# A change to a kernel

A Trainium2 kernel in raw Bass. Each change is traced through the code before it is run; then its result is given, and at the end why.

## The inputs

From the reference program:

~~~python
D_MODEL = 1024
BATCH = 1
SEQ = 256
DEPTH = 2
DEC_BATCH = 8
DEC_SEQ = 4
PAST_LEN = 256
PAGE_SIZE = 128
HEAD_DIM = 64
N_HEADS_A = D_MODEL // HEAD_DIM
MOBA_BLOCK = 256
MOBA_TOPK = 3
MOBA_QCHUNK = 128
DIL_GROUPS = ((128, 1), (512, 4), (2048, 16))
N_GROUPS_B = len(DIL_GROUPS)
N_HEADS_B = D_MODEL // (2 * HEAD_DIM)
W_MAX = max(w for w, _ in DIL_GROUPS)
ROT_DIM = HEAD_DIM // 4
ROPE_THETA = 500000.0
ATTN_SCALE = HEAD_DIM ** -0.5
D_FF = 2816
N_EXPERTS = 8
TOP_K = 2
D_FF_EXPERT = 3584
MOE_BLOCK = 128
N_A_LAYERS = DEPTH // 2
N_B_LAYERS = DEPTH - N_A_LAYERS
N_DENSE = (DEPTH + 1) // 2
N_MOE = DEPTH // 2
RMS_EPS = 1e-6
kernel_name = 'yoco_moba_dilated_moe_step'
~~~

The reference program's inputs, by name, type and shape:

~~~text
x_prompt: float32 [1, 256, 1024]
x_sample: float32 [8, 4, 1024]
cache_a_k: float32 [1, 20, 128, 16, 64]
cache_a_v: float32 [1, 20, 128, 16, 64]
cache_b_k: float32 [8, 256, 8, 64]
cache_b_v: float32 [8, 256, 8, 64]
page_table: int32 [8, 2]
norm_attn_a: float32 [1, 1024]
w_qkv_a: float32 [1, 1024, 3072]
qnorm_a: float32 [1, 64]
knorm_a: float32 [1, 64]
w_o_a: float32 [1, 1024, 1024]
norm_kv_b: float32 [1024]
w_kv_b: float32 [1024, 1024]
knorm_b: float32 [64]
norm_attn_b: float32 [1, 1024]
w_q_b: float32 [1, 1024, 1536]
qnorm_b: float32 [1, 64]
w_o_b: float32 [1, 512, 1024]
norm_ffn: float32 [2, 1024]
w_gu_dense: float32 [1, 1024, 5632]
w_down_dense: float32 [1, 2816, 1024]
w_router: float32 [1, 1024, 8]
w_gu_moe: float32 [1, 8, 1024, 7168]
w_down_moe: float32 [1, 8, 3584, 1024]
~~~

## The kernel

This version passes the check below. Parts that the changes do not touch are left out, as marked.

~~~python
import concourse.bass as bass
from concourse import mybir
from contextlib import ExitStack
F32 = mybir.dt.float32
F32R = mybir.dt.float32r
I32 = mybir.dt.int32
ALU = mybir.AluOpType
ACT = mybir.ActivationFunctionType
AXX = mybir.AxisListType.X
AXXY = mybir.AxisListType.XY
P = 128
D = 1024
KD = D // P
SEQ = 256
NSEQ, QLEN = 8, 4
# ... lines 16 to 18 left out
PAGE = 128
NPHYS = 20
DH = 64
HA, HB, GB = 16, 8, 3
FF = 2816
KF = FF // P
NE = 8
FE = 3584
KE = FE // P
SCALE = DH ** -0.5
EPS = 1e-6
NEG = -1e30
TB = [(0, P), (P, P), (2 * P, NSAMP)]
PIECE = 2048
RAW = 6
RING = 12
SPL = 3
QKV_P, WO_P, GU_P, DN_P, KV_P, QB_P, WOB_P = 12, 4, 22, 16, 4, 6, 2
PRE = QKV_P + WO_P + GU_P + DN_P + KV_P + QB_P + WOB_P
CAP, NG = 96, 3
HALF_W = (512, 384)
EXP_GU = 32
DN_CHUNKS = [2] * 12 + [1] * 4
EXP_DN = len(DN_CHUNKS)
PER = EXP_GU + EXP_DN
# ... lines 44 to 49 stand in the diff
                  ("ones", P), ("slots", P), ("expert", NE * 3), ("over", 2 * NE * 2), ("row0", 3 * NE), ("extra", NE), ("fold", NE),
                  ("g_attn_a", KD), ("g_ffn0", KD), ("g_kv", KD), ("g_attn_b", KD), ("g_ffn1", KD),
                  ("qn_a", 1), ("kn_a", 1), ("qn_b", 1), ("kn_b", 1), ("eps", 1)):
    CONST[_name] = (_at, _at + _n)
    _at += _n
NCONST = _at
MASK_A = 384 + 2 * NSAMP
REGION = 98176
MASK_B = GB * 384 + 2 * GB * T
NBLK = NE + OVER
P_, S_ = "p", "s"
PARTNER = [*range(8, 16), *range(0, 8), *range(16, 32)]
UNITS_A = [(P_, 0), (S_, 0), (P_, 1), (S_, 1), (P_, 2), (S_, 2), (P_, 3), (P_, 4), (P_, 5), (S_, 3), (P_, 6), (P_, 7)]
UNITS_B = [(P_, 0), (S_, 0), (P_, 1), (S_, 1), (P_, 2), (P_, 3)]
def unit_jobs(units):
    jobs, of = [], []
    for kind, i in units:
        of.append(list(range(len(jobs), len(jobs) + (2 if kind == P_ else 1))))
        jobs += [(kind, 2 * i), (kind, 2 * i + 1)] if kind == P_ else [(kind, i)]
    return jobs, of
def build_program(nc, io):
    ctx = ExitStack()
    with ctx:
        def sb(name, shape, dt=F32):
            return ctx.enter_context(nc.sbuf_tensor(name, shape, dt))
        named = {}
        def sem(name):
            if name not in named:
                named[name] = ctx.enter_context(nc.semaphore(name))
            return named[name]
# ... lines 80 to 83 left out
        wexp = nc.alloc_sbuf_tensor_at("wexp", [P, RING, PIECE], F32, offset=nc.sbuf_base - 4 * RING * PIECE)
# ... lines 85 to 94 left out
        def con(name, rows=P):
            a, b = CONST[name]
            return cst[0:rows, a:b]
# ... lines 98 to 154 left out
        def score_unit(b, k, g):
            t = next(i for i, js in enumerate(b["of"]) if k in js)
            first, n = b["of"][t][0], len(b["of"][t])
            return b["ng"] * first + n * g + k - first
# ... lines 159 to 192 left out
        xgs = at("xgs", 89088, [P, D])
        out_toks = at("out_toks", 73728, [P, D])
        rw = sb("rw", [P, KD, NE])
# ... lines 196 to 209 left out
        h_rows = nc.dram_tensor("h_rows", (NBLK + 1, CAP, D), F32, kind="Internal").ap()
        o_rows = nc.dram_tensor("o_rows", (NBLK + 1, CAP, D), F32, kind="Internal").ap()
        h_flat, o_flat = (x.rearrange("b s d -> (b s) d") for x in (h_rows, o_rows))
        def whole(rows, i):
            return rows[i].rearrange("s d -> (s d)").rearrange("(p n) -> p n", p=P)
        def block_rows(rows, n):
            return rows[bass.ds(n, 1)].rearrange("b s d -> (b s) d")
        T_E, T_H, T_N = 0, OVER + 1, 2 * OVER + 2
        pgt = sb("pgt", [1, 2 * NSEQ], I32)
# ... lines 219 to 224 left out
        W += [cols(io["w_qkv_a"][0], 256 * i, 256) for i in range(QKV_P)]
        W += [cols(io["w_o_a"][0], 256 * i, 256) for i in range(WO_P)]
        for i in range(GU_P // 2):
            W += [cols(io["w_gu_dense"][0], o + 256 * i, 256) for o in (0, FF)]
        for i in range(DN_P):
            W += [cols(io["w_down_dense"][0][1408 * (i % 2):1408 * (i % 2 + 1), :], P * (i // 2), P)]
        W += [cols(io["w_kv_b"], 256 * i, 256) for i in range(2)]
        W += [cols(io["w_q_b"][0], 256 * i, 256) for i in range(QB_P)]
        W += [cols(io["w_kv_b"], 512 + 256 * i, 256) for i in range(2)]
        W += [cols(io["w_o_b"][0], 512 * i, 512) for i in range(WOB_P)]
        assert len(W) == PRE and PRE % RAW == 0 and PRE % SPL == 0 and PER % RING == 0 and RING == RAW + 2 * SPL
        raw_loaded = [sem(f"raw_loaded{i}") for i in range(RAW)]
        exp_loaded = raw_loaded + [sem(f"exp_loaded{i}") for i in range(RAW, RING)]
# ... lines 238 to 294 left out
        def key_load(eng, b, n):
# ... lines 296 to 303 left out
            if b is A:
                for j in range(2):
                    pg = eng.value_load(pgt[0:1, 2 * seq + j:2 * seq + j + 1], min_val=0, max_val=NPHYS - 1)
                    eng.dma_start(b["keys"][slot][:, :, P * j:P * j + P],
                                  io["cache_a_k"][bass.ds(pg, 1), lo:lo + 512, :].rearrange("a (c p) n -> p (a c) n", p=P)).then_inc(loaded, 16)
            else:
                eng.dma_start(b["keys"][slot][:, :, 0:PAST], io["cache_b_k"][seq].rearrange("(c p) n -> p c n", p=P)).then_inc(loaded, 32)
# ... lines 311 to 316 left out
            ins.then_inc(sem(f"new_keys_{tg}"), 1)
        def query_block(eng, copy, b, gr):
            tg, nj, ng, groups = b["tag"], b["nj"], b["ng"], b["nj"] // 4
            if gr == 0:
                eng.wait_ge(sem(f"qblk_{tg}"), 1)
                eng.wait_ge(sem(f"finished_{tg}"), b["nrot"])
            else:
                eng.wait_ge(sem(f"scored_{tg}"), sample_scored(b, groups - 1))
            for g in range(ng):
                for r in range(2):
                    n, step = 4 * b["qrow"], b["qrow"] + 8
                    blk = b["qblk"][64 * r:64 * r + 64, g * n:g * n + n + 32].rearrange("p (s x) -> p s x", x=step)[:, :, 0:b["qrow"]]
                    ins = copy(blk.rearrange("p s (j c) -> p s j c", c=32)[:, :, :, QLEN * r:QLEN * r + QLEN],
                                        b["qT"][64 * r:64 * r + 64, g * nj:(g + 1) * nj, SEQ + 16 * gr:SEQ + 16 * gr + 16]
                                        .rearrange("p j (s q) -> p s j q", q=QLEN))
            ins.then_inc(sem(f"qblk_{tg}"), 1)
        @block.sync
        def _(eng):
            eng.dma_start(cst[:, G0:NCONST], io["const"][:, G0:NCONST]).then_inc(sem("gains_loaded"), 16)
            eng.dma_start(xT[:, :, :], io["xT"]).then_inc(sem("x_loaded"), 16)
            eng.dma_start(cst[:, F0:F0 + P], io["const"][:, F0:F0 + P]).then_inc(sem("sum_loaded"), 16)
            for p in range(2):
                load_piece(eng, p, W[p])
            for lo, hi in ((0, F0), (F0 + P, G0)):
                eng.dma_start(cst[:, lo:hi], io["const"][:, lo:hi]).then_inc(sem("const_loaded"), 16)
# ... lines 342 to 348 stand in the diff
                load_piece(eng, p, W[p])
            for n in range(2, 5):
                key_load(eng, A, n)
            eng.wait_ge(sem("normed_a"), A["nv"])
            for n in range(5, 2 * A["nj"]):
                key_load(eng, A, n)
            eng.wait_ge(sem("scored_a"), sample_scored(A, A["nj"] // 2 - 1))
            for p in range(P_WO + 2, P_WO + WO_P):
                load_piece(eng, p, W[p])
            eng.wait_ge(sem("spv_done_a"), 2 * A["nj"])
            for p in range(P_WO + WO_P, PRE):
                load_piece(eng, p, W[p])
                if p == P_DN:
                    eng.wait_ge(sem("zeros_ready"), 1)
                    eng.dma_start(whole(o_rows, NBLK), zeros[:, :, :].rearrange("p r d -> p (r d)")).then_inc(sem("out_stored"), 16)
            def expert_piece(e, q):
                lo, hi = P * EXP_AT[q], P * EXP_AT[q + 1]
                return io["w_moe"][bass.ds(e, 1), lo:hi].rearrange("e (p n) -> p e n", p=P)
            def expert_load(n, q, e):
                slot, size = q % RING, EXP_SIZE[q % PER]
                eng.dma_start(wexp[:, slot:slot + 1, 0:size], expert_piece(e, q % PER)).then_inc(exp_loaded[slot], 16)
            for q in range(2):
                eng.wait_ge(pieces_split, PRE - RAW + q + 1)
                expert_load(0, q, 0)
            for n in range(4):
                key_load(eng, B, n)
            eng.wait_ge(sem("normed_b"), B["nv"])
            for n in range(4, 2 * B["nj"]):
                key_load(eng, B, n)
            eng.wait_ge(sem("scored_b"), sample_scored(B, 0))
            eng.wait_ge(sem("spv_done_b"), 2 * B["nj"])
            for q in range(2, RING):
                if q < RAW:
                    eng.wait_ge(pieces_split, PRE - RAW + q + 1)
# ... lines 383 to 404 stand in the diff
            with eng.If(over == 0):
                expert_loads(NE - 1, NE - 1, None, None, last=True)
            with eng.Else():
                with eng.Fori(0, OVER) as t:
                    e = entry(bass.ds(t + T_E, 1), NE - 1)
                    e_next = entry(bass.ds(t + T_E + 1, 1), NE - 1)
                    h_next = entry(bass.ds(t + T_H + 1, 1), NBLK - 1)
                    expert_loads(t + NE - 1, e, e_next, h_next)
                expert_loads(OVER + NE - 1, NE - 1, None, None, last=True)
            for i in range(6):
                c, half = i // 2, i % 2
                t0, w = TB[c]
                eng.wait_ge(sem("y_added"), i + 1)
                eng.dma_start(io["y"][t0:t0 + w, 512 * half:512 * half + 512], xtok[0:w, c, 512 * half:512 * half + 512])\
                    .then_inc(sem("y_stored"), 16)
# ... lines 420 to 430 stand in the diff
            def sine(b, r):
                eng.wait_ge(sem(f"shuffled_{b['tag']}"), r + 1)
                nc.gpsimd.tensor_tensor(sq[:, 5 + r % 3], sq[:, 5 + r % 3], con("sin"), ALU.mult).then_inc(sem(f"waved_{b['tag']}"), 1)
            def store_keys(b, out):
                k0 = 8 if b is A else 0
                for half in range(2):
                    lo, hi = b["nj"] // 2 * half, b["nj"] // 2 * (half + 1)
                    eng.wait_ge(sem(f"finished_{b['tag']}"), k0 + hi)
                    eng.dma_start(out[P * lo:P * hi, :].rearrange("(j p) t -> p j t", p=P), b["kT"][:, lo:hi, :])\
                        .then_inc(sem(f"k_stored_{b['tag']}"), 16)
            def clear_queries(b):
                nc.gpsimd.memset(b["qblk"][:, :], 0.0).then_inc(sem(f"qblk_{b['tag']}"), 1)
            def store_values(b, out):
                eng.wait_ge(sem(f"vtok_done_{b['tag']}"), b["nj"])
                eng.dma_start(out[0:SEQ, :].rearrange("(b p) n -> p b n", p=P), b["vtok"][:, 0:2, :]).then_inc(sem(f"v_stored_{b['tag']}"), 16)
                eng.dma_start(out[SEQ:T, :], b["vtok"][0:NSAMP, 2, :]).then_inc(sem(f"v_stored_{b['tag']}"), 16)
            def value_load(b, n):
                tg, slot = b["tag"], n % b["vring"]
                z, groups = n // 4, b["nj"] // 4
                seq, lo = 4 * (z // groups) + n % 4, 512 * (z % groups)
                loaded = sem(f"vraw_loaded{z}")
                if n >= b["vring"]:
                    eng.wait_ge(sem(f"spv_done_{tg}"), n - b["vring"] + 1)
                elif b["vraw_after"][slot] is not None:
                    eng.wait_ge(pieces_split, last_piece(b, b["vraw_after"][slot]) + 1)
                if b is A:
                    for j in range(2):
                        pg = eng.value_load(pgt[0:1, 2 * seq + j:2 * seq + j + 1], min_val=0, max_val=NPHYS - 1)
                        eng.dma_start(b["vraw"][slot][:, j, :], io["cache_a_v"][0][bass.ds(pg, 1), :, lo:lo + 512]
                                      .rearrange("a p n -> p (a n)")).then_inc(loaded, 16)
                else:
                    eng.dma_start(b["vraw"][slot], io["cache_b_v"][seq].rearrange("(j p) n -> p j n", p=P)).then_inc(loaded, 32)
            eng.wait_ge(sem("const_loaded"), 32)
            for r in range(A["nrot"]):
                cosine(A, r)
                sine(A, r)
                if 8 <= r < 12:
                    value_load(A, r - 8)
            for n in range(4, A["vring"]):
                value_load(A, n)
            store_keys(A, io["ak"])
            eng.wait_ge(sem("vtok_turned_a"), 4)
            clear_queries(A)
            for n in range(A["vring"], 2 * A["nj"]):
                value_load(A, n)
            store_values(A, io["av"])
            def norm_add(tag, before):
                for k in range(1, KD):
                    if k == 1:
                        eng.wait_ge(sem("norm_squared"), norm_count(tag, 0) - KD // 2)
                    else:
# ... lines 482 to 488 stand in the diff
            for i in range(NBLK + 1):
                eng.dma_start(whole(h_rows, i), zeros[:, :, :].rearrange("p r d -> p (r d)")).then_inc(sem("cleared"), 16)
            for i in range(NE, NBLK):
                eng.dma_start(whole(o_rows, i), zeros[:, :, :].rearrange("p r d -> p (r d)")).then_inc(sem("cleared"), 16)
            norm_add("norm_b", KD - 1)
            eng.wait_ge(sem("added_dn"), KD)
            eng.wait_ge(sem("out_stored"), 16)
            eng.wait_ge(sem("cleared"), 16 * (NBLK + 1 + OVER))
            eng.dma_start(B["mask"][:, :], io["mask_b"]).then_inc(sem("mask_loaded_b"), 16)
            for r in range(B["nrot"]):
                cosine(B, r)
                sine(B, r)
                if r == 12:
                    store_keys(B, io["bk"])
            eng.wait_ge(sem("gained_b"), B["nrot"])
            clear_queries(B)
            for n in (3, 4, 0, 1, 2):
                value_load(B, n)
            query_block(eng, nc.gpsimd.tensor_copy, B, 0)
            eng.wait_ge(sem("qblk_b"), 2)
            eng.wait_ge(pieces_split, B["pieces"] + (B["nrot"] + B["nv"]) // 2 + 2)
            new_keys(eng, nc.gpsimd.tensor_copy, B, 0)
            eng.wait_ge(sem("new_keys_b"), 1)
            def add_groups(k):
# ... lines 513 to 520 left out
            z1 = B["jobs"].index((S_, 1))
            z0 = B["jobs"].index((S_, 0))
            for k in range(len(B["jobs"])):
                if k == z0:
                    new_keys(eng, nc.gpsimd.tensor_copy, B, 1)
                    eng.wait_ge(sem("new_keys_b"), 2)
                    query_block(eng, nc.gpsimd.tensor_copy, B, 1)
                    eng.wait_ge(sem("qblk_b"), 3)
                add_groups(k)
                if k == z1 + 1:
                    for n in range(B["vring"], 2 * B["nj"]):
                        value_load(B, n)
            store_values(B, io["bv"])
            for k in range(1, KD):
                if k == 1:
                    eng.wait_ge(sem("row_squared"), 1)
                else:
                    eng.wait_ge(sem("row_added"), k - 1)
                eng.wait_ge(sem("row_squared"), k + 1)
                nc.gpsimd.tensor_tensor(sq[:, 0], sq[:, 0], sq[:, k], ALU.add).then_inc(sem("row_added"), 1)
            eng.wait_ge(sem("rows_ready"), 6)
            eng.wait_ge(sem("route_ready"), 2)
            for c in range(3):
                w = TB[c][1]
                for i in range(2):
# ... lines 546 to 551 stand in the diff
                    nc.gpsimd.indirect_dma_start(mixed[i][0:w, c, :], None, o_flat,
                                                 bass.IndirectOffsetOnAxis(ap=rowi[0:w, 2 + i, c:c + 1], axis=0)).then_inc(sem("rows_moved"), 16)
            for b in "ab":
                eng.wait_ge(sem(f"k_stored_{b}"), 32)
                eng.wait_ge(sem(f"v_stored_{b}"), 32)
        @block.tensor
        def _(eng):
            eng.wait_ge(sem("sum_loaded"), 16)
            def take(p):
                eng.wait_ge(pieces_split, p + 1)
            def norm_sum(tag, k):
                if k < KD // 2:
                    eng.wait_ge(sem("norm_squared"), k + 1)
                else:
                    eng.wait_ge(sem("x_squared"), k - KD // 2 + 1)
                ins = nc.tensor.matmul(ps[7][:, 0:T], con("featsum"), sq[:, k], start=k == 0, stop=k == KD - 1)
                if k == KD - 1:
                    ins.then_inc(sem("norm_summed"), 1)
            def norm_total(tag, added):
                eng.wait_ge(sem("norm_added"), added)
                nc.tensor.matmul(ps[NORM_BANK[tag]][:, 0:T], con("featsum"), sq[:, 0], start=True, stop=True).then_inc(sem("norm_summed"), 1)
            def first_tile():
                eng.wait_ge(hi_ready, 1)
                for k in range(KD):
                    eng.wait_ge(sem("norm_lo_ready"), norm_count("norm_a", k))
# ... lines 577 to 777 left out
            def residual(p0, tiles, tag, b, early=False):
                kn, xh, xl, tg = b["nj"], b["ohi"], b["olo"], b["tag"]
                per, groups = tiles[1], kn // 4
                first = 4 * (groups - 1)
                for m in range(2) if early else range(KD):
# ... lines 783 to 789 left out
                    for k in range(first) if early else range(first if m < 2 else 0, kn):
# ... lines 791 to 919 left out
            def take_expert(n, q):
                before = PRE // RAW if q % RING < RAW else 0
                eng.wait_ge(exp_loaded[q % RING], 16 * (PER // RING) * n + 16 * (before + q // RING + 1))
            def gate_or_up(n, q):
# ... lines 924 to 926 left out
                for r in range(NG):
                    for j in range(4):
                        ins = nc.tensor.matmul(ps[NG * part + r][32 * j:32 * j + 32, 0:wd], xg[:, r, 32 * k:32 * k + 32],
                                               wexp[:, q % RING, wd * j:wd * j + wd], start=k == 0, stop=k == KD - 1)
                ins.then_inc(pieces_used, 1)
            def expert_begin(n):
                eng.wait_ge(sem("xg_ready"), n + 1)
                for q in range(8):
                    gate_or_up(n, q)
            def expert(n, last=False):
                for q in range(8, EXP_GU):
                    if q == 8:
                        eng.wait_ge(sem("x_rows"), 6)
                    if q == 16:
                        eng.wait_ge(sem("silu_done"), 6 * n + NG)
                    if q == 24:
                        eng.wait_ge(sem("gated_up"), 6 * n + NG)
                    gate_or_up(n, q)
                    if last and q == 8:
                        eng.wait_ge(sem("out_copied"), n + 1)
                        one_hot_turn(0)
                        one_hot_turn(1)
                    if last and q == 11:
                        one_hot_turn(2)
                kk = 0
                for dq in range(EXP_DN):
                    q = EXP_GU + dq
                    take_expert(n, q)
                    if dq == 0:
                        eng.wait_ge(sem("act_ready"), 6 * n + NG)
                        eng.wait_ge(sem("out_copied"), n + 1)
                        if last:
                            eng.wait_ge(sem("pmt_copied"), NG)
                    for k in range(DN_CHUNKS[dq]):
                        if kk == 16:
                            eng.wait_ge(sem("act_ready"), 6 * n + 2 * NG)
                        for r in range(NG):
                            for j in range(4):
                                ins = nc.tensor.matmul(ps[6 + r // 2][32 * j:32 * j + 32, 256 * (r % 2):256 * (r % 2) + 256], act[:, r, 32 * kk:32 * kk + 32],
                                                       wexp[:, q % RING, k * D + 256 * j:k * D + 256 * j + 256],
                                                       start=kk == 0 and r != 1, stop=kk == KE - 1, skip_group_check=r < 2)
                        kk += 1
                    ins.then_inc(pieces_used, 1)
# ... lines 970 to 974 left out
            for n in range(NE - 1):
                expert(n)
# ... lines 977 to 979 left out
            with eng.If(over == 0):
                expert(NE - 1, last=True)
                scatter()
            with eng.Else():
                with eng.Fori(0, OVER) as t:
                    expert(t + NE - 1)
                    expert_begin(t + NE)
                expert(OVER + NE - 1, last=True)
                scatter()
        @block.scalar
        def _(eng):
# ... lines 991 to 1178 left out
            split_upto(PRE - 1)
            for k in range(KD):
                eng.wait_ge(sem("added_wob"), k + 1)
                nc.scalar.activation(sq[:, k], xT[:, k], ACT.Square).then_inc(sem("row_squared"), 1)
                if k == 4:
                    nc.scalar.activation(qs[:, 0:1], eps, ACT.Sqrt)
            eng.wait_ge(sem("routed"), 1)
            nc.scalar.activation(lg, ps[6][:, 0:T], ACT.Copy).then_inc(sem("logits_copied"), 1)
            eng.wait_ge(sem("mst_ready"), 1)
            eng.wait_ge(sem("rows_summed"), 1)
            nc.scalar.activation(mst[:, 0:2, 1], ps[5][:, 0:2], ACT.Sqrt, bias=eps, scale=1.0 / D)
            nc.scalar.activation(mst[0:NSAMP, 2, 1:2], ps[5][0:NSAMP, 2:3], ACT.Sqrt, bias=con("eps", NSAMP), scale=1.0 / D).then_inc(sem("column_ready"), 1)
            eng.wait_ge(sem("row_factor"), 1)
            for i in range(6):
                half, c = i % 2, i // 2
                w = TB[c][1]
                eng.wait_ge(sem("gained_turned"), i + 1)
                nc.scalar.activation(htok[0:w, c, 512 * half:512 * half + 512], ps[HN_BANK[i]][0:w, :], ACT.Copy, scale=mst[0:w, c, 2:3])\
                    .then_inc(sem("rows_ready"), 1)
            def copy_raw(i):
                half, c = i % 2, i // 2
                w = TB[c][1]
                eng.wait_ge(sem("x_turned"), i + 1)
                nc.scalar.activation(xtok[0:w, c, 512 * half:512 * half + 512], ps[X_BANK[i]][0:w, :], ACT.Copy).then_inc(sem("x_rows"), 1)
            def out_copy(i, tag):
# ... lines 1204 to 1210 stand in the diff
                    if half == 1:
                        eng.wait_ge(sem("gated_up"), 6 * n + r + 1)
# ... lines 1213 to 1219 stand in the diff
                        ins = nc.scalar.activation(out_toks[32 * r:32 * r + 32, 256 * j:256 * j + 256],
                                                   ps[6 + r // 2][row, 256 * (r % 2):256 * (r % 2) + 256], ACT.Copy)
                ins.then_inc(sem("out_copied"), 1)
                for r in range(NG):
                    silu(0, r)
                if last:
                    for r in range(NG):
                        eng.wait_ge(sem("one_hot_turned"), r + 1)
                        nc.scalar.activation(pmt4[:, r, :], ps[(6, 7, 6)[r]][:, 0:T], ACT.Copy).then_inc(sem("pmt_copied"), 1)
                for r in range(NG):
                    silu(1, r)
            for i in range(6):
                copy_raw(i)
# ... lines 1233 to 1239 stand in the diff
                expert(last, last=True)
                eng.wait_ge(pieces_used, PER * last + PER + PRE)
                eng.wait_ge(sem("last_stored"), 16)
                for i in range(2):
                    out_copy(i, "last_copied")
            with eng.If(over == 0):
                finish(NE - 1)
            with eng.Else():
                with eng.Fori(0, OVER) as t:
                    expert(t + NE - 1)
                finish(OVER + NE - 1)
        @block.vector
        def _(eng):
            eng.wait_ge(sem("gains_loaded"), 16)
            done = [0]
            def split_upto(p):
                while done[0] <= min(p, PRE - 1):
                    src = W[done[0]]
                    split_lo(eng, done[0], src.shape[1] * src.shape[2])
                    done[0] += 1
            steps = [0]
            def chain(ins):
                steps[0] += 1
                ins.then_inc(sem("vector_step"), 1)
                eng.wait_ge(sem("vector_step"), steps[0])
# ... lines 1265 to 1457 left out
                    for s in range(2):
                        t = 2 * i + s
                        eng.wait_ge(tile_sem(tiles_gu, 4 * i + 2 + s), tile_count(tiles_gu, 4 * i + 2 + s))
                        if t >= 4:
                            eng.wait_ge(sem("act_lo"), t - 3)
                        V.tensor_tensor(gate_u[:, t % 4], ps[4 * ((i + 1) % 2) + 2 + s][:, 0:T], rs[:, 0], ALU.mult).then_inc(sem("up_normed"), 1)
                        eng.wait_ge(sem("silued"), t + 1)
                        eng.wait_ge(sem("up_normed"), t + 1)
                        V.tensor_tensor(gate_u[:, t % 4], gate_s[:, t % 4], gate_u[:, t % 4], ALU.mult).then_inc(sem("gated"), 1)
                if i >= 1:
                    for s in range(2):
                        t = 2 * (i - 1) + s
                        eng.wait_ge(sem("act_hi"), t + 1)
                        V.tensor_tensor(gl[:, t], gate_u[:, t % 4], gh[:, t].bitcast(F32), ALU.subtract).then_inc(sem("act_lo"), 1)
            for m in range(KD):
                split_upto(P_DN + 2 * m + 3)
                eng.wait_ge(pieces_used, P_DN + 2 * m + 2)
                add_tile(m, "dn")
                norm_gain("norm_b", "g_kv", m)
                norm_lo("norm_b", m, hh, hl)
            eng.wait_ge(sem("norm_lo_ready"), norm_count("norm_b", KD - 1))
            for k in range(KD):
                norm_gain("norm_b2", "g_attn_b", k)
            for k in range(KD):
                norm_lo("norm_b2", k, hh2, hl2)
# ... lines 1483 to 1489 stand in the diff
            V.memset(pslot[:, :, :], 0.0)
            V.memset(ovf[:, 1, :], 1.0)
            V.memset(tabf[:, :], NE - 1.0)
            V.memset(sel[:, :, :], 0.0)
            chain(V.memset(mst[:, :, :], 1.0))
            V.memset(mst[:, :, 0], 0.0).then_inc(sem("mst_ready"), 1)
            for m in range(KD):
                eng.wait_ge(tile_sem(tiles_wob, m), tile_count(tiles_wob, m))
                add_tile(m, "wob")
                V.tensor_scalar(hn[:, m], xT[:, m], cst[:, g1 + m:g1 + m + 1], None, ALU.mult).then_inc(sem("x_gained"), 1)
            def s3(i, rows=P):
                return sel[0:rows, i, :].rearrange("p (c e) -> p c e", e=NE)
            def bc(col):
                return mst[:, :, col:col + 1].to_broadcast([P, 3, NE])
            iota = con("expert").rearrange("p (c e) -> p c e", e=NE)
            def first_max(src, top, onehot):
                chain(V.tensor_reduce(mst[:, :, top], s3(src), AXX, ALU.max))
                chain(V.tensor_tensor(s3(2), s3(src), bc(top), ALU.is_ge))
                chain(V.scalar_tensor_tensor(out=s3(3), in0=s3(2), scalar=-64.0, in1=iota, op0=ALU.mult, op1=ALU.add))
                chain(V.tensor_reduce(mst[:, :, 7], s3(3), AXX, ALU.min))
                chain(V.tensor_tensor(s3(onehot), s3(3), bc(7), ALU.is_equal))
            eng.wait_ge(sem("logits_turned"), 1)
            V.tensor_copy(sel[:, 1, 0:16], ps[7][:, 0:16])
            chain(V.tensor_copy(sel[0:NSAMP, 1, 16:24], ps[7][0:NSAMP, 16:24]))
            first_max(1, 5, 4)
# ... lines 1515 to 1564 left out
            V.transpose(xg[:, 2, :], ps[FIRST_BANKS[1]][:, 0:256]).then_inc(sem("xg_ready"), 1)
# ... lines 1566 to 1572 left out
            V.scalar_tensor_tensor(out=ovf[:, 3, 0:NE], in0=starts, scalar=float(CAP), in1=con("extra"), op0=ALU.mult, op1=ALU.add)
            V.tensor_tensor(s3(10), pslot[:, :, :], con("row0").rearrange("p (c e) -> p c e", e=NE), ALU.add)
            chain(V.tensor_scalar(s3(8), pslot[:, :, :], CAP + 0.5, None, ALU.is_gt))
            chain(V.tensor_tensor(s3(8), s3(8), ovf[:, 3, 0:NE].unsqueeze(1).to_broadcast([P, 3, NE]), ALU.mult))
            chain(V.tensor_tensor(s3(10), s3(10), s3(8), ALU.add))
            V.tensor_tensor(s3(8), s3(4), s3(10), ALU.mult)
            chain(V.tensor_tensor(s3(9), s3(5), s3(10), ALU.mult))
            V.tensor_reduce(rowf[:, 0, :], s3(8), AXX, ALU.add)
            chain(V.tensor_reduce(rowf[:, 1, :], s3(9), AXX, ALU.add))
            chain(V.tensor_scalar(rowf[:, 2:4, :], rowf[:, 0:2, :], float(CAP), None, ALU.add))
            V.tensor_copy(rowi.rearrange("p k c -> p (k c)"), rowf.rearrange("p k c -> p (k c)")).then_inc(sem("route_ready"), 1)
            chain(V.tensor_reduce(tabf[:, T_N:T_N + 1], ov(0), AXX, ALU.max))
            V.tensor_scalar(tabf[:, T_N:T_N + 1], tabf[:, T_N:T_N + 1], float(OVER), None, ALU.mult)
            chain(V.tensor_tensor(fours(0), four(ov(2)), cst[:, j0:j0 + OVER].unsqueeze(2).to_broadcast([P, OVER, 16]), ALU.is_equal))
            chain(V.tensor_tensor(fours(0), fours(0), four(ov(0)), ALU.mult))
            chain(V.tensor_reduce(ovf[:, 4, 0:OVER], fours(0), AXX, ALU.add))
            chain(V.tensor_tensor(fours(80), fours(0), four(ov_e), ALU.mult))
            chain(V.tensor_reduce(ovf[:, 5, 0:OVER], fours(80), AXX, ALU.add))
            V.tensor_scalar(tabf[:, T_E:T_E + OVER], ovf[:, 5, 0:OVER], NE - 1.0, None, ALU.add)
            V.memset(tabf[:, T_H + OVER:T_H + OVER + 1], NBLK - 1.0)
            chain(V.scalar_tensor_tensor(out=ovf[:, 6, 0:OVER], in0=cst[:, j0:j0 + OVER], scalar=-(OVER + 1.0), in1=ovf[:, 4, 0:OVER],
                                         op0=ALU.add, op1=ALU.mult))
            chain(V.tensor_scalar(tabf[:, T_H:T_H + OVER], ovf[:, 6, 0:OVER], NBLK - 1.0, None, ALU.add))
            V.tensor_copy(tab[:, :], tabf[:, :]).then_inc(sem("route_ready"), 1)
            eng.wait_ge(sem("column_ready"), 2)
            chain(V.tensor_scalar(mst[:, :, 5], mst[:, :, 4], 1.0, None, ALU.add))
            chain(V.reciprocal(mst[:, :, 6], mst[:, :, 5]))
            chain(V.tensor_tensor(mst[:, :, 7], mst[:, :, 6], mst[:, :, 4], ALU.mult))
# ... lines 1601 to 1607 stand in the diff
                    V.transpose(act[:, r, 32 * k0:32 * k0 + wd], am[:, r, 0:wd]).then_inc(sem("act_ready"), 1)
                def gate_up(half, r):
                    wd = HALF_W[half]
                    eng.wait_ge(sem("silu_done"), 6 * n + NG * half + r + 1)
                    eng.wait_ge(pieces_used, PER * n + PRE + 16 * half + 16)
                    if half == 1 or not first:
                        eng.wait_ge(sem("act_ready"), 6 * n + NG * half)
                    V.tensor_tensor(am[:, r, 0:wd], sg[:, r, 0:wd], ps[NG + r][:, 0:wd], ALU.mult).then_inc(sem("gated_up"), 1)
                if last:
                    one_hot_last()
                for half in range(2):
                    if half == 1 and last:
                        eng.wait_ge(sem("rows_moved"), 192)
                        eng.wait_ge(sem("x_rows"), 6)
                        eng.wait_ge(sem("route_ready"), 4)
                        for i in range(6):
                            add_mixed(i // 3, i % 3)
                    for r in range(NG):
                        gate_up(half, r)
                    for r in range(NG):
# ... lines 1628 to 1640 stand in the diff
            with eng.If(over == 0):
                expert(NE - 1, last=True)
                for i in range(6):
                    add_rows(i)
            with eng.Else():
                steps[0] = before_last
                with eng.Fori(0, OVER) as t:
                    expert(t + NE - 1)
                expert(OVER + NE - 1, last=True)
                for i in range(6):
                    add_rows(i)
def constants():
    import numpy as np
    c = np.zeros((P, NCONST), np.float32)
    def put(name, a):
        lo, hi = CONST[name]
        c[:, lo:hi] = a
    i = np.arange(P)
    put("ident", np.eye(P))
    side = i // DH
    put("headsum", (side[:, None] == np.arange(32)[None, :]) / DH)
    put("headspread", i[:, None] % 32 == side[None, :])
    put("featsum", np.full((P, P), 1.0 / D))
    half = DH // 8
    cos, sin = np.ones((P, T), np.float32), np.zeros((P, T), np.float32)
# ... lines 1666 to 1678 left out
    put("expert", np.tile(np.arange(NE), 3)[None, :] * np.ones((P, 1)))
    over = np.concatenate([np.repeat(np.arange(NE), 2) - (NE - 1.0), np.tile([1.0 * CAP, 2.0 * CAP], NE)])
    put("over", over[None, :] * np.ones((P, 1)))
    block = np.where(np.arange(NE) < NE - 1, np.arange(NE), NBLK - 1)
    put("row0", np.tile(1.0 * CAP * block - 1.0, 3)[None, :] * np.ones((P, 1)))
    put("extra", (1.0 * CAP * (NE - 3 - block))[None, :] * np.ones((P, 1)))
# ... lines 1685 to 1710 left out
    return tuple(np.where(m, 0.0, NEG).astype(np.float32) for m in (ma, mb))
# ... lines 1712 to 1722 left out
def kernel(x_prompt, x_sample, cache_a_k, cache_a_v, cache_b_k, cache_b_v, page_table,
           norm_attn_a, w_qkv_a, qnorm_a, knorm_a, w_o_a,
           norm_kv_b, w_kv_b, knorm_b, norm_attn_b, w_q_b, qnorm_b, w_o_b,
           norm_ffn, w_gu_dense, w_down_dense, w_router, w_gu_moe, w_down_moe):
# ... lines 1727 to 1740 left out
    arrays = dict(
# ... lines 1742 to 1744 left out
        page_table=np.asarray(page_table).reshape(1, 2 * NSEQ), w_qkv_a=w_qkv_a, w_o_a=w_o_a, w_kv_b=w_kv_b, w_q_b=w_q_b,
        w_o_b=w_o_b, w_gu_dense=w_gu_dense, w_down_dense=w_down_dense, w_router=w_router,
        w_moe=expert_weights(np.asarray(w_gu_moe)[0], np.asarray(w_down_moe)[0]))
    arrays = {f"in_{k}": np.ascontiguousarray(v) for k, v in arrays.items()}
    io = {k[3:]: nc.dram_tensor(k, v.shape, mybir.dt.from_np(v.dtype), kind="ExternalInput").ap() for k, v in arrays.items()}
    for name, shape in (("y", (T, D)), ("ak", (HA * DH, T)), ("av", (T, HA * DH)), ("bk", (HB * DH, T)), ("bv", (T, HB * DH))):
        io[name] = nc.dram_tensor(f"out_{name}", shape, F32, kind="ExternalOutput").ap()
    build_program(nc, io)
# ... lines 1753 to 1760 left out
~~~

## The check

Each version is built for the chip and then run in the instruction-level simulator with its race detector on. The run must end, and the outputs must be finite and agree with the reference within bounds. A version can fail by a data race, a semaphore race, a deadlock, NaN or inf, wrong values, a read of memory that it has not written, or a refusal by the build. The simulator fills memory that was never written with NaN and refuses most reads of bytes that still belong to an earlier tile. The race detector takes semaphore waits and drains, with what follows from them, as order. Queue order serves between TensorE's matmuls and transposes, except in the row-tile case below; on another engine it does not order a compute instruction's write after an earlier compute instruction's read, whatever the distance. It also counts as data races, when nothing orders them, two engines on one PSUM bank and 32-partition quadrant, reads included; two matmuls from different row tiles of one tiling mode into one bank and quadrant; and two Pool instructions in which different Q7 cores both read or both write the same 16 partitions, the cores being counted from each operand's start partition. A wait on an engine's compute instruction covers its earlier compute instructions. Most reads of SBUF or PSUM bytes last written under another tensor's name are refused, padding included.

## Change 1, to the kernel above

~~~diff
--- before.py
+++ after.py
@@ -44,6 +44,7 @@
 EXP_SIZE = [2048] * 16 + [1536] * 16 + [1024 * c for c in DN_CHUNKS]
 EXP_AT = [sum(EXP_SIZE[:q]) for q in range(PER + 1)]
 OVER = 5
+POOLED = NE - 2
 CONST = {}
 _at = 0
 for _name, _n in (("ident", P), ("headsum", 32), ("headspread", P), ("featsum", P), ("cos", T), ("sin", T), ("before", P),
@@ -342,7 +343,7 @@
             for p in range(2, RAW):
                 load_piece(eng, p, W[p])
             eng.dma_start(A["mask"][:, :], io["mask_a"]).then_inc(sem("mask_loaded_a"), 16)
-            eng.wait_ge(sem("pages_loaded"), 16)
+            eng.wait_ge(sem("pool_loaded"), 16)
             for n in range(2):
                 key_load(eng, A, n)
             for p in range(RAW, P_WO + 2):
@@ -383,22 +384,22 @@
                 else:
                     eng.wait_ge(pieces_used, PRE - SPL + (q - RAW) % SPL + 1 if q < RAW + SPL else PRE)
                 expert_load(0, q, 0)
-            def expert_loads(n, e, e_next, h_next, last=False):
+            def expert_loads(n, e, e_next, h_next, last=False, rows=True):
                 for q in range(RING, PER if last else PER + RING):
                     eng.wait_ge(pieces_used, PER * n + PRE + q - RING + 1)
                     expert_load(n, q, e if q < PER else e_next)
-                    if q == RING + 2:
+                    if q == RING + 2 and rows:
                         eng.wait_ge(sem("out_copied"), n + 1)
                         eng.dma_start(block_rows(o_rows, n), out_toks[0:CAP, :])\
                             .then_inc(sem("last_stored" if last else "out_stored"), 16)
-                    if q == 20 and not last:
+                    if q == 20 and rows and not last:
                         eng.wait_ge(sem("rows_moved"), 96)
                         eng.wait_ge(sem("xg_ready"), n + 1)
                         eng.dma_start(xgs[:, :], h_flat[bass.ds(h_next * CAP, P), :]).then_inc(sem("xg_loaded"), 16)
             def entry(at, most):
                 return eng.value_load(tab[0:1, at], min_val=0, max_val=most)
             for n in range(NE - 2):
-                expert_loads(n, n, n + 1, n + 1)
+                expert_loads(n, n, n + 1, n + 1, rows=False)
             eng.wait_ge(sem("route_ready"), 3)
             over = entry(slice(T_N, T_N + 1), OVER)
             expert_loads(NE - 2, NE - 2, entry(slice(T_E, T_E + 1), NE - 1), entry(slice(T_H, T_H + 1), NBLK - 1))
@@ -420,11 +421,11 @@
             eng.wait_ge(sem("y_stored"), 96)
         @block.gpsimd
         def _(eng):
-            eng.dma_start(pgt[0:1, :], io["page_table"]).then_inc(sem("pages_loaded"), 16)
+            eng.dma_start(pgt[0:1, :], io["page_table"]).then_inc(sem("pool_loaded"), 16)
             eng.wait_ge(sem("x_loaded"), 16)
             for k in range(KD // 2, KD):
                 nc.gpsimd.tensor_tensor(sq[:, k], xT[:, k], xT[:, k], ALU.mult).then_inc(sem("x_squared"), 1)
-            eng.wait_ge(sem("pages_loaded"), 16)
+            eng.wait_ge(sem("pool_loaded"), 16)
             def cosine(b, r):
                 eng.wait_ge(sem(f"gained_{b['tag']}"), r + 1)
                 nc.gpsimd.tensor_tensor(b["dest"][r], b["gained"][r % 4], con("cos"), ALU.mult).then_inc(sem(f"waved_{b['tag']}"), 1)
@@ -482,7 +483,7 @@
                         eng.wait_ge(sem("norm_added"), before + k - 1)
                     eng.wait_ge(sem("norm_squared"), norm_count(tag, k) - KD // 2)
                     nc.gpsimd.tensor_tensor(sq[:, 0], sq[:, 0], sq[:, k], ALU.add).then_inc(sem("norm_added"), 1)
-            eng.dma_start(rw[:, :, :], io["w_router"][0].rearrange("(k p) e -> p k e", p=P)).then_inc(sem("router_loaded"), 16)
+            eng.dma_start(rw[:, :, :], io["w_router"][0].rearrange("(k p) e -> p k e", p=P)).then_inc(sem("pool_loaded"), 16)
             norm_add("norm_f", 0)
             nc.gpsimd.memset(zeros[:, :, :], 0.0).then_inc(sem("zeros_ready"), 1)
             eng.wait_ge(sem("zeros_ready"), 1)
@@ -546,6 +547,12 @@
                     nc.gpsimd.indirect_dma_start(h_flat, bass.IndirectOffsetOnAxis(ap=rowi[0:w, i, c:c + 1], axis=0),
                                                  htok[0:w, c, :], None).then_inc(sem("rows_moved"), 16)
             eng.wait_ge(sem("rows_moved"), 96)
+            for n in range(POOLED):
+                eng.wait_ge(sem("xg_ready"), n + 1)
+                eng.dma_start(xgs[:, :], h_flat[(n + 1) * CAP:(n + 1) * CAP + P, :]).then_inc(sem("pool_loaded"), 16)
+                eng.wait_ge(sem("out_copied"), n + 1)
+                eng.dma_start(o_rows[n], out_toks[0:CAP, :]).then_inc(sem("block_stored"), 16)
+            eng.wait_ge(sem("block_stored"), 16 * POOLED)
             eng.wait_ge(sem("last_stored"), 16)
             for i in range(2):
                 for c, (t0, w) in enumerate(TB):
@@ -1204,7 +1211,7 @@
                 r0, nr = 2 * i, 2 - i
                 nc.scalar.activation(out_rows[:, r0:r0 + nr, :].rearrange("p r d -> p (r d)"), ps[6 + i][:, 0:256 * nr], ACT.Copy)\
                     .then_inc(sem(tag), 1)
-            def expert(n, last=False):
+            def expert(n, last=False, pooled=False):
                 def silu(half, r):
                     wd = HALF_W[half]
                     eng.wait_ge(pieces_used, PER * n + PRE + 16 * half + 8)
@@ -1213,7 +1220,12 @@
                     nc.scalar.activation(sg[:, r, 0:wd], ps[r][:, 0:wd], ACT.Silu).then_inc(sem("silu_done"), 1)
                 nc.scalar.activation(qs[:, 0:1], eps, ACT.Silu)
                 eng.wait_ge(pieces_used, PER * n + PRE)
-                eng.wait_ge(sem("out_stored"), 16 * n + 16)
+                if pooled:
+                    eng.wait_ge(sem("out_stored"), 16)
+                    if n > 0:
+                        eng.wait_ge(sem("block_stored"), 16 * n)
+                else:
+                    eng.wait_ge(sem("out_stored"), 16 * (n - POOLED) + 16)
                 for r in range(NG):
                     for j in range(4):
                         row = slice(32 * j, 32 * j + 32)
@@ -1233,7 +1245,8 @@
             eng.wait_ge(sem("mst_ready"), 2)
             nc.scalar.activation(mst[:, :, 4], mst[:, :, 3], ACT.Exp).then_inc(sem("column_ready"), 1)
             for n in range(NE - 1):
-                expert(n)
+                expert(n, pooled=n <= POOLED)
+            eng.wait_ge(sem("block_stored"), 16 * POOLED)
             eng.wait_ge(sem("route_ready"), 3)
             over = eng.value_load(tab[0:1, T_N:T_N + 1], min_val=0, max_val=OVER)
             def finish(last):
@@ -1483,7 +1496,7 @@
             project(B, tiles_b)
             attend(B)
             split_upto(PRE - 1)
-            eng.wait_ge(sem("router_loaded"), 16)
+            eng.wait_ge(sem("pool_loaded"), 32)
             g1 = CONST["g_ffn1"][0]
             chain(V.memset(rwg[:, :, :], 0.0))
             V.tensor_tensor(rwg[:, :, 0:NE], rw[:, :, :], cst[:, g1:g1 + KD].unsqueeze(2).to_broadcast([P, KD, NE]), ALU.mult).then_inc(sem("router_scaled"), 1)
@@ -1601,7 +1614,7 @@
             V.tensor_tensor(s3(2), s3(4), bc(6), ALU.mult)
             chain(V.tensor_tensor(s3(3), s3(5), bc(7), ALU.mult))
             V.tensor_tensor(gslot[:, :, :], s3(2), s3(3), ALU.add).then_inc(sem("route_ready"), 1)
-            def expert(n, first=False, last=False):
+            def expert(n, first=False, last=False, pooled=False):
                 def turn(half, r):
                     wd, k0 = HALF_W[half], 16 * half
                     eng.wait_ge(sem("gated_up"), 6 * n + NG * half + r + 1)
@@ -1628,13 +1641,16 @@
                         turn(half, r)
                 if not last:
                     eng.wait_ge(pieces_used, PER * n + PRE + EXP_GU)
-                    eng.wait_ge(sem("xg_loaded"), 16 * n + 16)
+                    if pooled:
+                        eng.wait_ge(sem("pool_loaded"), 16 * n + 48)
+                    else:
+                        eng.wait_ge(sem("xg_loaded"), 16 * (n - POOLED) + 16)
                     for r in range(NG):
                         for j in range(4):
                             ins = V.transpose(xg[32 * j:32 * j + 32, r, :], xgs[32 * r:32 * r + 32, 256 * j:256 * j + 256])
                     ins.then_inc(sem("xg_ready"), 1)
             for n in range(NE - 1):
-                expert(n, first=n == 0)
+                expert(n, first=n == 0, pooled=n < POOLED)
             eng.wait_ge(sem("route_ready"), 3)
             over = eng.value_load(tab[0:1, T_N:T_N + 1], min_val=0, max_val=OVER)
             before_last = steps[0]
~~~

### Trace

1. Hunks in order.
 - `POOLED = NE - 2`, which is 6.
 - Sync: the page wait becomes `pool_loaded` >= 16.
 - Sync: `expert_loads` gains `rows`. For n = 0..5 it no longer stores `out_toks` or loads `xgs`.
 - Pool: the page-table load and its wait move to `pool_loaded`.
 - Pool: the router load into `rw` moves to `pool_loaded`.
 - Pool: a new loop over n = 0..5 loads `xgs` from `h_flat` and stores `out_toks` to `o_rows[n]`, using `block_stored`. A final wait for 96 follows.
 - Scalar: `expert` gains `pooled`, which changes the waits before `out_toks` is rewritten. One extra `block_stored` wait follows the static loop.
 - Vector: the router wait becomes `pool_loaded` >= 32.
 - Vector: the `xgs` wait becomes `16 * n + 48` for n < 6, else `xg_loaded` at `16 * (n - POOLED) + 16`.

2. Can the one semaphore `pool_loaded` satisfy a wait with the wrong DMA? The Trainium skill's DMA page warns that two DMAs in flight on one semaphore can fill each other's count.
 - The page-table load brings it to 16. Pool itself runs `eng.wait_ge(sem("pool_loaded"), 16)` before it ever issues the router load, so sync's wait for 16 needs exactly the page load.
 - The router load brings it to 32. The first `xgs` load is issued after `xg_ready` >= 1. The printed first increment of that semaphore is on Vector, after `project(B, ...)` and the wait for 32. The router load has therefore landed in full by then.
 - Load n = 0 brings 48, and Vector waits 16·0 + 48 = 48. Load 1 needs `xg_ready` >= 2, which Vector gives only after its wait for 48. Load 5 brings 128, and Vector waits 16·5 + 48 = 128.
 No two of these DMAs are ever in flight together.

3. `xgs` write after read. Load n is issued after `xg_ready` >= n + 1.
 - For n = 3, that is the increment on the last transpose of expert 2, which read the previous `xgs`. A compute instruction's completion covers the engine's earlier compute ones, so all twelve transposes are covered.
 - Sync's first load is at n = 6. It waits `xg_ready` >= 7, given by Vector after load 5 was consumed. It raises `xg_loaded` to 16, and Vector at n = 6 waits 16·0 + 16.
 - In the overflow loop n = t + 7, so t = 0 waits 32, the second sync load. These counts agree.

4. Are the source rows the same? Before, `h_next * CAP` with `h_next = n + 1`; now `(n + 1) * CAP`, for P = 128 rows. At n = 5 that is rows 576 to 703 of 14·96 = 1344, in range. The writers of `h_flat` are the clears and the scatters. Pool waited for `cleared` at 16·(NBLK + 1 + OVER), and `eng.wait_ge(sem("rows_moved"), 96)` stands directly before the loop. Every row read is written and landed.

5. `out_toks`. Scalar's expert n raises `out_copied` to n + 1, then Pool stores to `o_rows[n]`, with shape [96, 1024] on both sides. Scalar may rewrite the buffer only after that store:
 - n = 0: `out_stored` >= 16, the zero store, as before (16·0 + 16).
 - n = 1: `block_stored` >= 16, store 0.
 - n = 6: `block_stored` >= 96, all six stores. `pooled=n <= POOLED` correctly includes 6, because the store before expert 6 is Pool's store 5.
 - n = 7: `out_stored` >= 16·1 + 16 = 32, the zero store plus sync's store of block 6.
 - Loop trip t: 16·(t + 1) + 16. Sync has then made t + 1 block stores plus the zero store.
 No off-by-one remains. Store n + 1 cannot start before store n lands, since scalar's copy waits for it, so `block_stored` has one DMA in flight at a time.

6. `out_stored` for two producers in time: could block 6's store meet a wait meant for the zero store? Sync issues it after `out_copied` >= 7, which scalar gives after its own `out_stored` >= 16 waits. The two are ordered.

7. `o_rows` readers. The final gathers from `o_flat` follow `block_stored` >= 96 and `last_stored` >= 16. Block 6 and the overflow stores are covered through scalar: the last expert waits for all earlier `out_stored` counts, gives `out_copied`, and sync's last store follows. Blocks 0..5 are covered directly by the new wait. The clears in Pool cover blocks 8 and up, which do not overlap `o_rows[0..5]`.

8. Could the new Pool loop deadlock? At n, Pool needs `xg_ready` n + 1 and then `out_copied` n + 1. Scalar needs `pieces_used` at PER·n + PRE and store n - 1. Tensor's down phase of expert n needs `out_copied` n + 1, which does not depend on Pool's load n + 1. Vector's end of expert n needs load n, issued already on `xg_ready` n + 1. Nothing else on Pool is wanted until the `mixed` gathers, which come after `last_stored`. Vector's `rows_moved` >= 192 lies in the last expert only. Sync with `rows=False` waits only on `pieces_used`, so weight loads go on. The order is acyclic on the printed lines; tensor lines 970 to 974 and 977 to 979 are left out.

9. Waits lost by moving the first `xgs` load. Sync issued it at q = 20, after `pieces_used` >= PRE + 9 and `out_copied` >= 1. The former covered tensor's q == 8 wait for `x_rows` >= 6. Could `xgs`, at bytes 89088 to 93183 of the shared region, still be in use by something covered only by that wait? Pool's remaining order includes `rows_ready` 6, `route_ready` 2, `rows_moved` 96 and `xg_ready` 1, which cover the `htok` scatter and Vector's first transposes. `x_rows` concerns copying `X_BANK` into `xtok`; `xtok` lives on to the y stores, so it cannot share bytes with `xgs`. The source of the raw turn and the other placements are in left-out lines. No printed line shows an overlap, so this stays a residual risk.

10. Legality. Both DMAs move F32 to F32 between SBUF and DRAM on the Pool queue, without cast. Their offsets are static. `n > 0` is evaluated only on the `pooled` branch, where n is a Python integer. `n - POOLED` with n = `t + NE - 1` is the same kind of expression as the loop already uses. Semaphore names: two go (`pages_loaded`, `router_loaded`) and two come (`pool_loaded`, `block_stored`), so the count is unchanged.

11. Weighing: no fault was found. The riskiest new access is Pool's first load into `xgs`, closed for its source by `rows_moved` >= 96 and for its consumers by `pool_loaded` >= 48. Only an unseen alias in the region could turn it into a data race. The version is expected to pass.

Verdict before the run: it passes the check (chance of passing: 77 in 100).

### Result

The version passed the check. It also gave the right result on a Trainium2 chip.

## Why change 1 passed

A near version failed with a data race:

~~~text
RaceCondition: Single-core race (core 0)
WRITE(out_toks_119) without proper synchronization with prior op READ(out_toks_119) that updates block_stored to 96, but this WRITE only waited on block_stored >= 80. The prior op is SDMA packets on SWDGE queue 0 (qPoolDynamic) engines 0,1,2,3,4,5,6,7,8,9,10,11,12,13,14,15 (#87 on engine 0).
Prior Instruction I-3044 :  PL DMACopy wait:S[out_copied]>=6 out=[dt.float32@o_rows_set+491520:[[1024, 96], [1, 1024]]] in=[dt.float32@out_toks_119_set:[[1024, 96], [1, 1024]]] queue=qPoolDynamic mode=Copy oob_is_err=True cce_op=AluOpType.bypass single_packet=False ant_dge_precooked=False  update:S[block_stored]+=16
[cut]
~~~

From that version to this one:

~~~diff
--- before.py
+++ after.py
@@ -1246,5 +1246,5 @@
             nc.scalar.activation(mst[:, :, 4], mst[:, :, 3], ACT.Exp).then_inc(sem("column_ready"), 1)
             for n in range(NE - 1):
-                expert(n, pooled=n < POOLED)
+                expert(n, pooled=n <= POOLED)
             eng.wait_ge(sem("block_stored"), 16 * POOLED)
             eng.wait_ge(sem("route_ready"), 3)
~~~

The easiest place to break is `out_toks` when its store changes hands at n = 6. The copy of expert 6 overwrites the rows that Pool's store n = 5 reads, while from n = 6 on sync makes the stores. The code's `expert(n, pooled=n <= POOLED)` puts scalar's n = 6 on the branch `eng.wait_ge(sem("block_stored"), 16 * n)`, which is 96: all six Pool stores, each adding 16.

In the near version `n < POOLED` sends n = 6 to the else branch. There the wait is `out_stored` >= 16·(6 − 6) + 16 = 16, already met by the zero store. Scalar's last `block_stored` wait is then that of n = 5, 80. The message says just that: the WRITE "only waited on block_stored >= 80", against a READ that updates it to 96. I-3044 waits `out_copied` >= 6 and writes at 491520 = 5·96·1024, so it is store n = 5. The WRITE is scalar's copy at n = 6, the only trip that the differing line changes; the message as cut prints no instruction for it. The wait for 96 after the static loop also stands in the near version, but comes after that write.

The deciding rule agrees in message and skill page: a DMA's bytes are settled only once its full semaphore count has arrived.

The trace in hindsight. The forecast was right. Step 5 decided it: "n = 6: `block_stored` >= 96", with the reason that store 5 is Pool's; the near run confirms that very line. Recounted: loads 48 to 128 in step 2, `xg_ready` 7 in step 3, rows 576 to 703 of 1344 in step 4, 32 at n = 7 in step 5, PRE + 9 in step 9. 

Steps 8 and 9 rested partly on left-out lines. The pass settles them for the path that ran: no deadlock and no reported conflict on `xgs`; the chip run gave the right result. Which side of `over == 0` ran is not printed, so the other side counts as not run.

To carry over. When the stores of a reused buffer move from one queue and semaphore to another for part of a loop, check the first trip after the hand-over: its overwrite must wait on the old queue's last store, so the writer's bound can differ by one from the store loop's.
